# A change to a kernel

A Trainium2 kernel in raw Bass. Each change is traced through the code before it is run; then its result is given, and at the end why.

## The inputs

From the reference program:

~~~python
D_MODEL = 2048
BATCH = 1
SEQ = 512
DEPTH = 1
EXPAND = 2
D_MIX = EXPAND * D_MODEL
W_CONV = D_MIX // 2
W_ATTN = D_MIX - W_CONV
HEAD_DIM = 128
N_HEADS = W_ATTN // HEAD_DIM
CONV_WIDTH = 31
Q_BLOCK = 128
LN_EPS = 1e-5
DN_ALPHA = (2.0 * DEPTH) ** 0.25
DN_BETA = (8.0 * DEPTH) ** -0.25
SPLIT_SIZES = (
    W_CONV,
    W_CONV,
    W_CONV,
    W_ATTN,
    W_ATTN,
    W_ATTN,
    N_HEADS,
    W_ATTN,
)
D_IN = sum(SPLIT_SIZES)
kernel_name = "hybrid_conformer_conv_fox_attn_deepnorm"
_drawn_inputs = setup_inputs
def setup_inputs(seed: int = 0) -> dict:
    key = jax.random.key(seed)
    ks = jax.random.split(key, 12)
    x = jax.random.normal(ks[0], (BATCH, SEQ, D_MODEL), jnp.float32)
    w_in = jax.random.normal(ks[1], (D_MODEL, D_IN), jnp.float32) * D_MODEL ** -0.5
    b_small = 0.02 * jax.random.normal(ks[2], (D_IN,), jnp.float32)
    b_forget = 2.0 + 2.0 * jax.random.uniform(ks[3], (N_HEADS,), jnp.float32)
    f_off = sum(SPLIT_SIZES[:6])
    b_in = b_small.at[f_off:f_off + N_HEADS].set(b_forget)
    w_dw = jax.random.normal(ks[4], (CONV_WIDTH, W_CONV), jnp.float32) * CONV_WIDTH ** -0.5
    b_dw = 0.02 * jax.random.normal(ks[5], (W_CONV,), jnp.float32)
    g_conv_norm = 1.0 + 0.05 * jax.random.normal(ks[6], (W_CONV,), jnp.float32)
    b_conv_norm = 0.02 * jax.random.normal(ks[7], (W_CONV,), jnp.float32)
    w_out = jax.random.normal(ks[8], (D_MIX, D_MODEL), jnp.float32) * (D_MIX ** -0.5) * DN_BETA
    b_out = 0.02 * jax.random.normal(ks[9], (D_MODEL,), jnp.float32)
    g_post = 1.0 + 0.05 * jax.random.normal(ks[10], (D_MODEL,), jnp.float32)
    b_post = 0.02 * jax.random.normal(ks[11], (D_MODEL,), jnp.float32)
    return {"x": x, "w_in": w_in, "b_in": b_in, "w_dw": w_dw, "b_dw": b_dw,
            "g_conv_norm": g_conv_norm, "b_conv_norm": b_conv_norm,
            "w_out": w_out, "b_out": b_out, "g_post": g_post, "b_post": b_post}
def setup_inputs(seed=0):
    import zlib
    import numpy as np
    out = dict(_drawn_inputs(seed))
    spreads = {}
    factors = {'b_dw': 8.0, 'g_conv_norm': 7.41, 'b_conv_norm': 28.145, 'b_out': 3.336, 'b_post': 2.912}
    for name, (base, spread) in spreads.items():
        noise = np.random.default_rng([zlib.crc32(name.encode()), seed]).standard_normal(out[name].shape)
        drawn = base * np.exp(spread * noise) if base else spread * noise
        out[name] = __import__('jax').numpy.asarray(drawn.astype(out[name].dtype))
    for name, factor in factors.items():
        out[name] = (out[name] * factor).astype(out[name].dtype)
    return out
~~~

## The kernel

This version passes the check below. Parts that the changes do not touch are left out, as marked.

~~~python
import math
from contextlib import ExitStack
import concourse.bass as bass
from concourse import mybir
F32 = mybir.dt.float32
F32R = mybir.dt.float32r
ACT = mybir.ActivationFunctionType
ALU = mybir.AluOpType
P = 128
SEQ = 512
D = 2048
KT = D // P
HALF = KT // 2
NT = SEQ // P
HEADS = D // P
# ... lines 16 to 20 left out
TOK = SEQ // 2
# ... lines 22 to 26 left out
HEAD_GROUPS = 3 * HEADS
GROUPS = HEAD_GROUPS + HEADS // 2
UNITS = 7 * GROUPS
# ... lines 30 to 32 left out
SLOTS = 3
R1, R1_ODD, R2, R5, U_BANK, BANK_A, BANK_B, BANK_C = range(8)
# ... lines 35 to 40 left out
PR_AT = [P * i * (i + 1) // 2 for i in range(NT + 1)]
OUT_ORDER = (1, 7, 6, 5, 4, 3, 2)
OUT_UNITS = 7 * HEADS
OUT_RING = 5
OUT_PAIRS = OUT_UNITS // 2
# ... lines 46 to 54 stand in the diff
LOW_AT, F_WIDE = 32, 48
def slot_unit(g, s):
    if g == 0:
        return s if s < 2 else s - 1 if s > 2 else None
    if g == GROUPS:
        return UNITS if s == 2 else None
# ... lines 61 to 63 left out
UNIT_OF = {at(g, m): (g, m) for g in range(GROUPS) for m in ORDER}
# ... lines 65 to 77 left out
def out_n(u):
    return UNITS + u if u else UNITS - 1
def product_at(m):
    return HEADS * OUT_ORDER.index(m)
def build(nc, x, w_in, b_in, w_dw, b_dw, g_cn, b_cn, w_out, b_out, g_post, b_post, out, scratch):
    attn_dram = nc.dram_tensor("attn_rows_dram", (HEADS, P, SEQ), F32).ap()
    conv_dram = nc.dram_tensor("conv_rows_dram", (HEADS, P, SEQ), F32).ap()
# ... lines 85 to 87 left out
    with ctx:
        def sb(name, shape, dt=F32, where=ctx):
            return where.enter_context(nc.sbuf_tensor(name, shape, dt))
        def sem(name):
            return ctx.enter_context(nc.semaphore(name))
        over = ExitStack()
# ... lines 94 to 103 left out
        w_end = [None] * 6
        for h in range(2):
            w_end[h] = sb(f"w_end{h}", [P, 2, 1024], F32R, over)
            w_end[2 + h] = sb(f"w_end{2 + h}", [P, 2, 1024], F32R, over)
            sb(f"w_end_gap{h}", [P, D], F32, over)
            w_end[4 + h] = sb(f"w_end{4 + h}", [P, 2, 1024], F32R, over)
            sb(f"w_end_rest{h}", [P, 3, D], F32, over)
        over.close()
# ... lines 112 to 118 left out
        over.close()
        xh = sb("xh", [P, 7, HALF, TOK], F32R)
        xl = sb("xl", [P, 7, HALF, TOK], F32R)
        whl = sb("whl", [P, SLOTS, 2, 1024], F32R)
        over = ExitStack()
# ... lines 124 to 126 left out
        over.close()
        sb("raw_01234b", [P, OUT_RING, 1024], F32, over)
        gpost_b = sb("gpost_b", [P, D], F32, over)
        over.close()
        raw = sb("raw", [P, RING, 1024])
        over = ExitStack()
# ... lines 133 to 135 left out
        f_raw = sb("f_raw", [P, 2, HALF, HEADS], F32, over)
        f_sum = sb("f_sum", [P, HALF, HEADS], F32, over)
# ... lines 138 to 143 stand in the diff
        f_low = sb("f_low", [P, SEQ], F32, over)
        over.close()
        cin = sb("cin", [P, 4, SEQ], F32, over)
        sq_sum = sb("sq_sum", [P, SEQ], F32, over)
        th_z = sb("th_z", [P, 2, SEQ], F32, over)
        mean = sb("mean", [P, SEQ], F32, over)
        rstd = sb("rstd", [P, SEQ], F32, over)
# ... lines 151 to 158 stand in the diff
        vl = sb("vl", [P, SEQ], F32R)
        probs = sb("probs", [P, PR_AT[NT]])
        bpost_b = sb("bpost_b", [P, D], F32, over)
        over.close()
        tiles = sb("tiles", [P, 4, SEQ])
# ... lines 164 to 169 stand in the diff
        mask = sb("mask", [P, P])
        mean_w = sb("mean_w", [P, P])
# ... lines 172 to 188 left out
        ps = ctx.enter_context(nc.psum_tensor("ps", [P, 8, SEQ], F32))
# ... lines 190 to 193 left out
        fm, fcum = c_tiles[0:HEADS, 0, :], c_tiles[0:HEADS, 1, :]
        one_row = csum[0:HEADS, :]
# ... lines 196 to 202 stand in the diff
            g, m = UNIT_OF[n]
            return raw[:, ring(g, SOURCE[m]), :]
        def raw_out(u):
            return raw[:, u % OUT_RING, :]
        def w_high(n):
            return whl[:, n % SLOTS, 0, :]
        def w_low(n):
            return whl[:, n % SLOTS, 1, :]
# ... lines 211 to 222 stand in the diff
        def y_sum(v):
            k = 2 * (v % HALF)
            return ys[k // HALF][:, k % HALF:k % HALF + 2, :]
        def y_source(v):
# ... lines 227 to 232 left out
                return y_rows(yc, v, slice(TOK, SEQ))
            if m == 2:
# ... lines 235 to 242 stand in the diff
            return yc[j // 4][:, j % 4, :]
        def bias(table, kind, i):
# ... lines 245 to 254 left out
        cent_stored = [sem(f"cent_stored{n}") for n in range(4)]
# ... lines 256 to 266 left out
        xh_done, xl_done = sem("xh_done"), sem("xl_done")
        rows_turned, cols_done, taps_done = sem("rows_turned"), sem("cols_done"), sem("taps_done")
        fw_high, fw_vec, fw_done = sem("fw_high"), sem("fw_vec"), sem("fw_done")
        f_done, f_act, f_vec = sem("f_done"), sem("f_act"), sem("f_vec")
        high_done, low_done, unit_done = sem("high_done"), sem("low_done"), sem("unit_done")
        t1_done, t2_done = sem("t1_done"), sem("t2_done")
        p1_done, p5_done, nu1_done = sem("p1_done"), sem("p5_done"), sem("nu1_done")
        c11_done, c12_done, c21_done, c22_done = sem("c11_done"), sem("c12_done"), sem("c21_done"), sem("c22_done")
# ... lines 275 to 283 left out
        z1_tanh, z2_tanh, z1_done, z2_done = sem("z1_tanh"), sem("z2_tanh"), sem("z1_done"), sem("z2_done")
        cent_done, sq_done, sq_added = sem("cent_done"), sem("sq_done"), sem("sq_added")
        var_done, rstd_act, rstd_vec = sem("var_done"), sem("rstd_act"), sem("rstd_vec")
# ... lines 287 to 291 left out
        end_done, fin_vec, fin_act = sem("end_done"), sem("fin_vec"), sem("fin_act")
# ... lines 293 to 296 left out
        def _(sp):
# ... lines 298 to 360 left out
            def store_z2(g):
                j = 2 * (g - HEAD_GROUPS)
                sp.wait_ge(z2_done, g - HEAD_GROUPS + 1)
                sp.dma_start(z_dram[j + 1, :, :], tile_of(g, 1)).then_inc(z2_stored[g % 2], 16)
            def store_z1(g):
# ... lines 366 to 377 stand in the diff
            def load_x(q, dst, tokens, half):
# ... lines 379 to 399 left out
            for g in range(2, GROUPS):
                loads(g)
                copies(g)
                if g >= 4 and g % 3 == 1 and g <= HEAD_GROUPS + 1:
# ... lines 404 to 407 left out
                    if i:
                        sp.wait_ge(conv_done, i)
                        sp.dma_start(conv_dram[i - 1, :, :], c_tiles[:, (i - 1) % 2, :]).then_inc(c_stored[(i - 1) % 2], 16)
# ... lines 411 to 415 left out
                if g == HEAD_GROUPS + 3:
                    sp.wait_ge(conv_done, HEADS)
                    sp.dma_start(conv_dram[HEADS - 1, :, :], c_tiles[:, 1, :]).then_inc(c_stored[1], 16)
                    sp.wait_ge(c_stored[0], 8 * HEADS)
                    sp.wait_ge(c_stored[1], 8 * HEADS)
                    sp.wait_ge(pv_done, HEADS)
# ... lines 422 to 429 stand in the diff
                    sp.wait_ge(a_loaded[q], 16)
                sp.dma_start(ya[q][:, :, c], attn_dram[4 * q:4 * q + 4, :, c].rearrange("h p s -> p h s")) \
                  .then_inc(a_loaded[q], 16)
            def load_c(q):
                j = CONV_ORDER[4 * q]
                sp.dma_start(yc[q][:, :, :], conv_dram[j:j + 4, :, :].rearrange("h p s -> p h s")).then_inc(cin_loaded[q], 16)
# ... lines 436 to 442 left out
            g = GROUPS - 1
# ... lines 444 to 451 left out
            sp.wait_ge(unit_done, at(g, 1) + 1)
# ... lines 453 to 457 left out
            sp.wait_ge(unit_done, at(g, 2) + 1)
            load_a(0, 2)
            for n in range(4):
                sp.wait_ge(cent_stored[n], 64)
            sp.wait_ge(unit_done, at(g, 3) + 1)
# ... lines 463 to 469 left out
            for u in range(OUT_RING, OUT_UNITS):
                sp.wait_ge(low_done, out_n(u - OUT_RING) + 1)
# ... lines 472 to 476 left out
                if u in (13, 17):
                    sp.wait_ge(unit_done, at(g, 4) + 1)
# ... lines 479 to 600 left out
                    pool.wait_ge(rows_scaled, 2 * (t - 2) + h + 1)
                    repeat_row(res[t][:, c], b_post[c], bpost_added, True)
# ... lines 603 to 618 stand in the diff
                    out_high(n - UNITS if n > UNITS else 0)
                    return
                g, m = UNIT_OF[n]
                if m == 1:
                    act.wait_ge(block_in[B11][g % 2], parity(g))
                elif m == 2:
                    act.wait_ge(block_in[B21][g % 2], parity(g))
                elif m == 3:
                    act.wait_ge(block_in[B22][g % 2], parity(g))
                elif m == 4:
                    act.wait_ge(t4_in[g % 2], parity(g))
                elif m == 5:
                    act.wait_ge(t1_done, g + 1)
                elif m == 6:
                    act.wait_ge(t2_done, g + 1)
                else:
                    act.wait_ge(t3_in[g % 2], parity(g))
                if n >= 3:
                    act.wait_ge(unit_done, n - 2)
                nc.scalar.activation(w_high(n), source(n), ACT.Copy).then_inc(high_done, 1)
            def x_high(f):
                at_f = 4 * X_ORDER.index(f)
                for b in range(4):
                    act.wait_ge(xt_turned, X_BANKS if f == 2 else at_f + b + 1)
                    nc.scalar.activation(xh[:, f, 2 * b:2 * b + 2, :].rearrange("p k t -> p (k t)"), ps[:, x_bank(at_f + b), :],
# ... lines 644 to 663 left out
            nc.scalar.activation(cols[:, :], ps[:, R5, 0:7 * HEADS], ACT.Copy).then_inc(cols_done, 1)
            nc.scalar.activation(cn[:, :], ps[:, R5, P:P + 3 * HEADS], ACT.Copy).then_inc(cols_done, 1)
            nc.scalar.activation(hcn[:, :], ps[:, R5, P:P + 3 * HEADS], ACT.Copy, scale=0.5).then_inc(cols_done, 1)
            act.wait_ge(cols_done, 3)
            def forget(step):
                if step == 0:
                    act.wait_ge(f_done, 1)
                    nc.scalar.activation(f_low[0:HEADS, :], ps[LOW_AT:LOW_AT + HEADS, U_BANK, :], ACT.Copy).then_inc(f_act, 1)
                    return
                act.wait_ge(f_vec, 1)
                nc.scalar.activation(fa, fz, ACT.Abs).then_inc(f_act, 1)
                act.wait_ge(f_act, 2)
                nc.scalar.activation(fa, fa, ACT.Exp, scale=-1.0).then_inc(f_act, 1)
                act.wait_ge(f_act, 3)
                nc.scalar.activation(fa, fa, ACT.Ln, bias=one[0:HEADS, :]).then_inc(f_act, 1)
            def evict(g, s):
                if s == 1 and g < GROUPS:
                    (kind, i), _ = kinds_of(g)
                    act.wait_ge(unit_done, at(g, 1) + 1)
# ... lines 683 to 686 left out
                if s == 3 and g:
                    (kind, i), _ = kinds_of(g - 1)
                    act.wait_ge(unit_done, at(g - 1, 4) + 1)
                    nc.scalar.activation(tile_of(g - 1, 0)[:, TOK:SEQ], ps[:, (g - 1) % 2, 0:TOK], ACT.Identity,
                                         bias=bias(cols, kind, i)).then_inc(c21_done, 1)
                if s == 4:
                    _, (kind, i) = kinds_of(g)
                    act.wait_ge(unit_done, at(g, 5) + 1)
# ... lines 695 to 698 left out
                if s == 5:
                    _, (kind, i) = kinds_of(g)
                    act.wait_ge(unit_done, at(g, 6) + 1)
                    if g:
                        act.wait_ge(c12_done, g)
                    nc.scalar.activation(nu1[:, :], ps[:, g % 2, 0:TOK], ACT.Identity, bias=bias(cols, kind, i), scale=-1.0) \
                      .then_inc(nu1_done, 1)
            def attention(g, s):
                if g % 3 == 1 and g < HEAD_GROUPS:
                    i = g // 3
                    if s == 1:
                        if i:
                            act.wait_ge(pv_done, i)
                        act.wait_ge(c12_done, g)
# ... lines 713 to 717 left out
                if g % 3 == 2 and g < HEAD_GROUPS:
# ... lines 719 to 725 left out
                    if s == 2:
                        act.wait_ge(kl_done, i + 1)
                        act.wait_ge(c12_done, g)
# ... lines 729 to 735 left out
                    if s == 6:
                        act.wait_ge(v_turned, i + 1)
                        nc.scalar.activation(vh[:, :], ps[:, BANK_C, :], ACT.Copy).then_inc(vh_done, 1)
                if g % 3 == 0 and 0 < g <= HEAD_GROUPS:
                    i = g // 3 - 1
                    if s == 0:
                        act.wait_ge(p_turned, 3 * i + 1)
                        nc.scalar.activation(pth[:, 0:512], ps[:, BANK_A, :], ACT.Copy).then_inc(pth_done, 1)
                        act.wait_ge(p_turned, 3 * i + 2)
                        nc.scalar.activation(pth[:, 512:1024], ps[:, BANK_B, :], ACT.Copy).then_inc(pth_done, 1)
                    if s == 1:
                        act.wait_ge(c12_done, g)
# ... lines 748 to 750 left out
                    if s == 2:
                        act.wait_ge(p_turned, 3 * i + 3)
                        nc.scalar.activation(pth[:, 1024:PT_LEN], ps[:, BANK_C, 0:TOK], ACT.Copy).then_inc(pth_done, 1)
            def gates(g, s):
# ... lines 755 to 757 left out
                if s == 1:
                    act.wait_ge(c12_done, g)
                    act.wait_ge(c22_done, g)
                    if m > 1:
                        act.wait_ge(z2_done, m - 1)
# ... lines 763 to 765 left out
                if s == 4:
                    act.wait_ge(c21_done, g)
                    if m > 1:
                        act.wait_ge(z1_done, m - 1)
                    nc.scalar.activation(th_z[:, 0, :], tile_of(g - 1, 0), ACT.Tanh, scale=0.5).then_inc(z1_tanh, 1)
            def square(j):
# ... lines 772 to 777 stand in the diff
                    act.wait_ge(rstd_vec, 1)
                    nc.scalar.activation(root_tmp, var_row, ACT.Ln).then_inc(rstd_act, 1)
# ... lines 780 to 782 left out
            for g in range(GROUPS):
                for s in range(7):
                    n = slot_unit(g, s)
                    if n:
# ... lines 787 to 794 stand in the diff
                    if g == 0 and s == 4:
# ... lines 796 to 798 left out
                    if g == 0 and s == 6:
                        act.wait_ge(rows_turned, 2)
# ... lines 801 to 806 stand in the diff
                    if HEAD_GROUPS + 3 <= g < HEAD_GROUPS + 7 and s in (2, 4, 5):
# ... lines 808 to 810 left out
            def y_high(v):
                m, i = OUT_ORDER[v // HALF], v % HALF
# ... lines 813 to 822 stand in the diff
                    act.wait_ge(yc_done, HEADS)
                else:
                    act.wait_ge(y_summed, HALF * (7, 6, 5, 3).index(m) + i + 1)
                o = y_pair(yh, yh_end, v).rearrange("p (k t) -> p k t", k=2)
                nc.scalar.activation(o, y_source(v), ACT.Copy).then_inc(yh_done, 1)
            def finish_conv(j):
# ... lines 829 to 831 left out
                else:
                    act.wait_ge(low_done, UNITS - 1)
                    act.wait_ge(t3_in[(GROUPS - 1) % 2], parity(GROUPS - 1))
# ... lines 835 to 839 left out
            y_high(0)
            high(out_n(1))
            y_high(1)
            act.wait_ge(c12_done, GROUPS)
            act.wait_ge(c22_done, GROUPS)
            act.wait_ge(z2_done, GROUPS - 1 - HEAD_GROUPS)
            nc.scalar.activation(th_z[:, 1, :], tile_of(GROUPS - 1, 1), ACT.Tanh, scale=0.5).then_inc(z2_tanh, 1)
            high(out_n(2))
            evict(GROUPS, 3)
            act.wait_ge(c21_done, GROUPS)
            act.wait_ge(z1_done, GROUPS - 1 - HEAD_GROUPS)
            nc.scalar.activation(th_z[:, 0, :], tile_of(GROUPS - 1, 0), ACT.Tanh, scale=0.5).then_inc(z1_tanh, 1)
# ... lines 852 to 854 left out
            def scale_rows(t):
                act.wait_ge(fin_vec, INVERSE_AT[t - 2] + 4)
                for h in range(2):
                    act.wait_ge(scaled_done, 2 * (t - 2) + h + 1)
# ... lines 859 to 881 stand in the diff
        def _(pe):
# ... lines 883 to 886 left out
            def bank_of(g, m):
                return R2 if m == 2 else R5 if m in (3, 5) else g % 2
# ... lines 889 to 894 left out
            def unit(n):
# ... lines 896 to 898 left out
                elif m == 2 and g:
# ... lines 900 to 902 left out
                elif m == 4:
                    pe.wait_ge(c22_done, g + 1)
                elif m == 5:
                    if g:
                        pe.wait_ge(c12_done, g)
                    else:
                        pe.wait_ge(cols_done, 3)
                elif m == 6:
                    pe.wait_ge(p1_done, g + 1)
                elif m == 3:
                    pe.wait_ge(p5_done, g + 1)
# ... lines 914 to 920 stand in the diff
                        pe.wait_ge(xl_done, 4 * X_ORDER.index(FACTOR[m]) + k // 2 + 1)
                    last = product(n, k)
                    if (g, m) == (0, 5) and k % 2:
                        turn_x(X_ORDER[X_ORDER.index(FACTOR[m]) + 1], k // 2)
                last.then_inc(unit_done, 1)
            pe.wait_ge(const_done, 3)
            def turn_x(f, b):
                j = 4 * X_ORDER.index(f) + b
                if f in quarter and b % 2 == 0:
                    pe.wait_ge(x_loaded[quarter[f]][b // 2], 16)
                if f in made and b == 0:
# ... lines 932 to 937 stand in the diff
                        last = nc.tensor.transpose(ps[:, x_bank(j), o:o + P], x_rows_of[f][:, tile, P * k:P * (k + 1)],
                                                   ident[:, :])
                last.then_inc(xt_turned, 1)
            def f_terms(terms, first=False):
                for w, f, r in terms:
                    c = slice(TOK * r, TOK * (r + 1))
                    pe.wait_ge(xl_done, 4 * X_ORDER.index(f) + 4)
                    for k in range(HALF):
                        nc.tensor.matmul(ps[0:F_WIDE, U_BANK, c], f_w[:, w, k, :], xh[:, f, k, :],
                                         start=first and (w, k) == (0, 0), stop=False, skip_group_check=True)
                        last = nc.tensor.matmul(ps[0:HEADS, U_BANK, c], f_w[:, w, k, 0:HEADS], xl[:, f, k, :],
                                                start=False, stop=True, skip_group_check=True)
                return last
            quarter = {0: "11", 1: "12", 2: "22"}
            made = {3: ns1_done, 4: s2_done, 6: s4_done, 5: s3_done}
            for f in (0, 1):
                for b in range(4):
                    turn_x(f, b)
            pe.wait_ge(fw_done, 1)
            f_terms(((0, 0, 0), (2, 0, 1)), True)
            unit(0)
            def scores(i):
# ... lines 960 to 965 left out
                for b, o in ((3, ps[:, BANK_A, :]), (2, ps[:, BANK_B, 0:384]), (0, ps[:, BANK_B, 384:512]),
                             (1, ps[:, BANK_C, 0:TOK])):
                    m, c = slice(P * b, P * (b + 1)), slice(0, P * (b + 1))
                    last = mm3(o, qh[:, m], ql[:, m], kh[:, c], kl[:, c], b != 0)
                    if b != 2:
                        last.then_inc(scores_done, 1)
            def turn_v(i):
# ... lines 973 to 975 left out
                for b in range(NT):
                    last = nc.tensor.transpose(ps[:, BANK_C, P * b:P * (b + 1)], v[:, P * b:P * (b + 1)], ident[:, :])
                last.then_inc(v_turned, 1)
            def turn_p(i, j, bank, at_col):
                for b in range(j, NT):
                    o = at_col + P * (b - j)
                    last = nc.tensor.transpose(ps[:, bank, o:o + P], probs[:, PR_AT[b] + P * j:PR_AT[b] + P * (j + 1)],
                                               ident[:, :])
                return last
            def turn_p_ab(i):
                pe.wait_ge(probs_done, NT * (i + 1))
                turn_p(i, 0, BANK_A, 0).then_inc(p_turned, 1)
                turn_p(i, 1, BANK_B, 0)
                turn_p(i, 3, BANK_B, 384).then_inc(p_turned, 1)
            def turn_p_c(i):
                pe.wait_ge(vl_done, i + 1)
                turn_p(i, 2, BANK_C, 0).then_inc(p_turned, 1)
            def values(i):
                pe.wait_ge(ptl_done, 3 * (i + 1))
                for j in range(NT):
                    a, c = slice(P * j, P * (j + 1)), slice(PT_AT[j], PT_AT[j] + PT_N[j])
                    last = mm3(ps[:, BANK_A, P * j:SEQ], vh[:, a], vl[:, a], pth[:, c], ptl[:, c], j == 0)
                last.then_inc(pv_done, 1)
            for g in range(GROUPS):
                for s in range(7):
# ... lines 1001 to 1003 left out
                    if g == 0 and s == 1:
                        for b in range(4):
                            turn_x(3, b)
                        pe.wait_ge(rows_loaded, 16 * 5)
                        nc.tensor.transpose(ps[:, R5, 0:7 * HEADS], rows[0:7 * HEADS, 0:P], ident[0:7 * HEADS, 0:7 * HEADS])
# ... lines 1009 to 1027 stand in the diff
                        turn_v(g // 3)
                    if g < HEAD_GROUPS and g % 3 == 2 and s == 5:
# ... lines 1030 to 1034 left out
                    if g == HEAD_GROUPS + 2 and s == 4:
                        pe.wait_ge(csum_done, HEADS)
                        pe.wait_ge(ptl_done, 3 * HEADS)
                        nc.tensor.matmul(ps[:, BANK_B, :], mean_w[:, :], csum[:, :], start=True, stop=True) \
                          .then_inc(mean_done, 1)
                    if g == GROUPS - 1 and s == 2:
                        pe.wait_ge(sq_added, HEADS)
                        pe.wait_ge(mean_read, 1)
                        nc.tensor.matmul(ps[:, BANK_B, :], mean_w[:, :], sq_sum[:, :], start=True, stop=True) \
                          .then_inc(var_done, 1)
            def ready(u):
                pe.wait_ge(low_done, out_n(u) + 1)
                pe.wait_ge(yl_done, u // 2 + 1)
            def bank_free(m, n, g):
                if m == 1:
                    pe.wait_ge((conv_done, attn_done, rstd_vec, pv_done)[2 * n + g], (HEADS, HEADS, 1, HEADS)[2 * n + g])
                elif m == 7:
                    pe.wait_ge((c21_done, c21_done, c11_done, c12_done)[2 * n + g], GROUPS)
                elif m == 6:
                    pe.wait_ge(read_out[1], 2 * n + g + 1)
                elif m == 5:
                    pe.wait_ge(read_out[7], 2 * (2 * n + g + 1))
                elif m == 4:
                    pe.wait_ge(read_out[6], 2 * (2 * n + g + 1))
                elif m == 3:
                    pe.wait_ge(read_out[5], 2 * n + g + 1)
                elif m == 2:
                    pe.wait_ge(read_out[4], 2 * n + g + 1)
            def out_mm(u, n, g):
                m, k = OUT_ORDER[u // HEADS], u % HEADS
                if k == 0:
                    bank_free(m, n, g)
                o = TOK * (u % 2) + P * n
                a, c = slice(o, o + P), slice(SEQ * g, SEQ * (g + 1))
                v = u // 2
                return mm3(ps[:, out_bank(m, n, g), :], y_pair(yh, yh_end, v)[:, a], y_pair(yl, yl_end, v)[:, a],
                           out_w(u, 0)[:, c], out_w(u, 1)[:, c], k == 0 and m in (1, 7, 5, 2))
            def out_unit(u):
                ready(u)
                for n in range(2):
                    for g in range(2):
                        last = out_mm(u, n, g)
                last.then_inc(unit_done, 1)
            out_unit(0)
# ... lines 1079 to 1091 stand in the diff
            def low(n):
                dve.wait_ge(high_done, n + 1)
                if n in UNIT_OF:
                    vec.tensor_tensor(w_low(n), source(n), w_high(n), ALU.subtract).then_inc(low_done, 1)
                else:
                    u = n - UNITS if n > UNITS else 0
                    vec.tensor_tensor(out_w(u, 1), raw_out(u), out_w(u, 0), ALU.subtract).then_inc(low_done, 1)
# ... lines 1099 to 1114 left out
            def x_low(f):
# ... lines 1116 to 1118 left out
                for b in range(4):
# ... lines 1120 to 1122 left out
                    if f == 6:
                        vec.scalar_tensor_tensor(out=lo, in0=ps[:, x_bank(at_f + b), :], scalar=-1.0, in1=hi,
                                                 op0=ALU.mult, op1=ALU.subtract).then_inc(xl_done, 1)
                    else:
                        vec.tensor_tensor(lo, ps[:, x_bank(at_f + b), :], hi, ALU.subtract).then_inc(xl_done, 1)
# ... lines 1128 to 1154 left out
            def forget(step):
                if step == 0:
                    dve.wait_ge(f_act, 1)
                    dve.wait_ge(fbias_loaded, 16)
                    vec.scalar_tensor_tensor(out=fz, in0=ps[0:HEADS, U_BANK, :], scalar=fbias[:, :], in1=f_low[0:HEADS, :],
                                             op0=ALU.add, op1=ALU.add).then_inc(f_vec, 1)
                    return
                dve.wait_ge(f_act, 4)
                vec.scalar_tensor_tensor(out=fm, in0=fz, scalar=0.0, in1=fa, op0=ALU.min, op1=ALU.subtract) \
                   .then_inc(f_vec, 1)
                dve.wait_ge(vec_const, 4)
                dve.wait_ge(f_vec, 2)
                vec.tensor_tensor_scan(fcum, one_row, fm, 0.0, ALU.mult, ALU.add).then_inc(f_vec, 1)
                dve.wait_ge(f_vec, 3)
                vec.tensor_scalar(neg_cum[0:HEADS, :], fcum, -1.0 / SCALE, None, ALU.mult).then_inc(f_vec, 1)
                vec.memset(csum[:, :], 0.0).then_inc(vec_const, 1)
# ... lines 1171 to 1197 left out
            def evict(g, s):
                if s == 3 and g < GROUPS:
                    dve.wait_ge(p1_done, g + 1)
                    dve.wait_ge(unit_done, at(g, 2) + 1)
# ... lines 1202 to 1204 left out
                if s == 6 and g < GROUPS:
                    dve.wait_ge(nu1_done, g + 1)
                    dve.wait_ge(unit_done, at(g, 3) + 1)
# ... lines 1208 to 1215 left out
                    vec.tensor_tensor(tile_of(g, 1)[:, 0:TOK], nu1[:, :], ps[:, R5, 0:TOK], ALU.subtract).then_inc(c12_done, 1)
                if s == 0 and g:
                    dve.wait_ge(p5_done, g)
                    dve.wait_ge(unit_done, at(g - 1, 7) + 1)
                    vec.tensor_tensor(tile_of(g - 1, 1)[:, TOK:SEQ], p5[:, :], ps[:, (g - 1) % 2, 0:TOK], ALU.subtract) \
                       .then_inc(c22_done, 1)
            def attention(g, s):
# ... lines 1223 to 1251 left out
                if g % 3 == 0 and 0 < g <= HEAD_GROUPS:
                    i = g // 3 - 1
                    if s == 0:
                        dve.wait_ge(vh_done, i + 1)
                        vec.tensor_tensor(vl[:, :], ps[:, BANK_C, :], vh[:, :], ALU.subtract).then_inc(vl_done, 1)
# ... lines 1257 to 1281 left out
            def gates(g, s):
# ... lines 1283 to 1285 left out
                if s == 2:
                    dve.wait_ge(z2_tanh, m)
                    o = tile_of(g - 1, 1)
                    vec.scalar_tensor_tensor(out=o, in0=th_z[:, 1, :], scalar=1.0, in1=o, op0=ALU.add, op1=ALU.mult) \
                       .then_inc(z2_done, 1)
                if s == 5:
                    dve.wait_ge(z1_tanh, m)
                    o = tile_of(g - 1, 0)
                    vec.scalar_tensor_tensor(out=o, in0=th_z[:, 0, :], scalar=1.0, in1=o, op0=ALU.add, op1=ALU.mult) \
                       .then_inc(z1_done, 1)
            def center(j):
                dve.wait_ge(mean_read, 1)
                dve.wait_ge(cin_loaded[j % 4], 16 * (j // 4 + 1))
                o = cin[:, j % 4, :]
                vec.tensor_tensor(o, o, mean[:, :], ALU.subtract).then_inc(cent_done, 1)
            def root():
                dve.wait_ge(var_done, 1)
                vec.tensor_scalar(var_row, ps[:, BANK_B, :], LN_EPS, None, ALU.add).then_inc(rstd_vec, 1)
# ... lines 1304 to 1312 left out
            def y_low(v):
                dve.wait_ge(yh_done, v + 1)
                o = y_pair(yl, yl_end, v).rearrange("p (k t) -> p k t", k=2)
                hi = y_pair(yh, yh_end, v).rearrange("p (k t) -> p k t", k=2)
                vec.tensor_tensor(o, y_source(v), hi, ALU.subtract).then_inc(yl_done, 1)
            dve.wait_ge(cols_done, 3)
            for g in range(GROUPS):
                for s in range(7):
# ... lines 1321 to 1324 left out
                    if n is not None:
                        if n:
                            low(n + 2)
# ... lines 1328 to 1331 left out
                        if n == 1:
# ... lines 1333 to 1344 stand in the diff
                    gated_head(g, s)
# ... lines 1346 to 1348 left out
                    if g == GROUPS - 1 and s == 3:
                        root()
                    if g == GROUPS - 1 and s == 6:
                        y_low(0)
            def sum_y(v):
                m, i = OUT_ORDER[v // HALF], v % HALF
                first, last = slice(0, TOK), slice(TOK, SEQ)
                if m == 7:
                    dve.wait_ge(a_loaded[i // 2], 32)
                    vec.tensor_tensor(y_sum(v), y_rows(ya, v, first), y_rows(ya, v, last), ALU.subtract).then_inc(y_summed, 1)
                elif m == 5:
                    dve.wait_ge(yc_done, HEADS)
                    o = y_rows(ya, v, last)
                    vec.tensor_tensor(o, y_rows(yc, v, last), o, ALU.subtract).then_inc(y_summed, 1)
                else:
# ... lines 1364 to 1366 left out
                    vec.scalar_tensor_tensor(out=o, in0=o, scalar=-1.0, in1=y_rows(yc, v, last if m == 6 else first),
# ... lines 1368 to 1373 left out
            def gated(j):
# ... lines 1375 to 1379 left out
                if j < 4:
                    dve.wait_ge(z1_done, GROUPS - HEAD_GROUPS)
                    dve.wait_ge(z2_done, GROUPS - HEAD_GROUPS)
# ... lines 1383 to 1397 left out
            def product_done(m):
                dve.wait_ge(unit_done, out_n(product_at(m) + HEADS - 1) + 1)
            def results(u):
                if u in (18, 20, 22, 24):
# ... lines 1402 to 1409 stand in the diff
                if 49 <= u < 57:
                    n, g = divmod((u - 49) // 2, 2)
# ... lines 1412 to 1417 left out
                if u in (65, 66, 67, 68):
                    n, g = divmod(u - 65, 2)
# ... lines 1420 to 1422 left out
                if u in (82, 83, 84, 85):
                    n, g = divmod(u - 82, 2)
# ... lines 1425 to 1427 left out
                if u in (97, 98, 99, 100):
                    n, g = divmod(u - 97, 2)
# ... lines 1430 to 1476 left out
            evict(GROUPS, 0)
            low(out_n(1))
            y_low(1)
# ... lines 1480 to 1486 stand in the diff
                    sum_y((u + 3) // 2)
                if u == 1:
                    gates(GROUPS, 5)
# ... lines 1490 to 1505 stand in the diff
                for g in range(2):
                    dve.wait_ge(end_done, 2 * t + g + 1)
# ... lines 1508 to 1537 left out
~~~

## The check

Each version is built for the chip and then run in the instruction-level simulator with its race detector on. The run must end, and the outputs must be finite and agree with the reference within bounds. A version can fail by a data race, a semaphore race, a deadlock, NaN or inf, wrong values, a read of memory that it has not written, or a refusal by the build. The simulator fills memory that was never written with NaN and refuses most reads of bytes that still belong to an earlier tile.

## Change 1, to the kernel above

~~~diff
--- before.py
+++ after.py
@@ -46,9 +46,11 @@
 T1, T2, T3, T4 = range(4)
 SUM_OF = {5: T1, 6: T2, 7: T3, 4: T4}
 CONV_ORDER = (12, 13, 14, 15, 0, 1, 2, 3, 4, 5, 6, 7, 8, 9, 10, 11)
-NORM_AT = (4, 6, 8, 10, 12, 14, 17, 20, 23, 26, 29, 32, 34, 36, 38, 40)
-END = 8
+NORM_AT = (4, 6, 8, 10, 12, 14, 16, 19, 22, 24, 27, 30, 32, 34, 36, 38)
+END = 6
 E0 = OUT_UNITS - END
+FOUR = 5
+AHEAD = 3
 MOMENTS_AT, INVERSE_AT = (0, 2, 12, 18), (4, 8, 14, 20)
 X_ORDER = (0, 1, 3, 4, 6, 5, 2)
 X_BANKS = 4 * len(X_ORDER)
@@ -138,6 +140,9 @@
         sb("probs_rest", [P, 2 * SEQ + PR_AT[NT] - 4 * HALF * F_WIDE - 3 * HALF * HEADS], F32, over)
         xs1 = sb("xs1", [P, 2, 1024], F32, over)
         over.close()
+        sb("parts_b", [P, 2048], F32, over)
+        whl_more = sb("whl_more", [P, 2, 1024], F32R, over)
+        over.close()
         sb("parts_a", [P, 2 * PT_LEN], F32, over)
         f_tmp = sb("f_tmp", [P, 2, SEQ], F32, over)
         neg_cum = sb("neg_cum", [P, SEQ], F32, over)
@@ -151,8 +156,6 @@
         over.close()
         yh = sb("yh", [P, 2, SEQ], F32R, over)
         yl = sb("yl", [P, 2, SEQ], F32R, over)
-        yh_end = sb("yh_end", [P, 2, SEQ], F32R, over)
-        yl_end = sb("yl_end", [P, 2, SEQ], F32R, over)
         over.close()
         parts = sb("parts", [P, 2 * PT_LEN], F32R)
         vh = sb("vh", [P, SEQ], F32R)
@@ -164,6 +167,9 @@
         p1 = sb("p1", [P, TOK])
         p5 = sb("p5", [P, TOK])
         nu1 = sb("nu1", [P, TOK])
+        yh_end = sb("yh_end", [P, SEQ], F32R, over)
+        yl_end = sb("yl_end", [P, SEQ], F32R, over)
+        over.close()
         c_tiles = sb("c_tiles", [P, 2, SEQ])
         csum = sb("csum", [P, SEQ])
         ident = sb("ident", [P, P])
@@ -196,7 +202,7 @@
         x_rows_of = {0: x11, 1: x12, 3: xs1, 4: x21, 6: x12, 5: x11, 2: x22}
         var_row, root_tmp = c_tiles[:, 0, :], csum[:, :]
         def x_bank(j):
-            return (BANK_A, BANK_B, BANK_C, R1_ODD)[j % 4]
+            return R5 if j == X_BANKS - 1 else (BANK_A, BANK_B, BANK_C, R1_ODD)[j % 4]
         def tile_of(g, f):
             return tiles[:, 2 * (g % 2) + f, :]
         def source(n):
@@ -211,12 +217,12 @@
         def z_slot(j):
             return tiles[:, j % 4, :]
         def out_w(u, low):
-            q = u - E0
-            if q < 0:
+            if u >= E0:
+                return w_end[u - E0][:, low, :]
+            if u < FOUR:
                 return whl[:, out_n(u) % SLOTS, low, :]
-            if q < 6:
-                return w_end[q][:, low, :]
-            return whl[:, (UNITS + E0 + q - 6) % SLOTS, low, :]
+            slot = (3, 1, 2, 0)[(u - FOUR) % 4]
+            return whl_more[:, low, :] if slot == 3 else whl[:, slot, low, :]
         def y_rows(where, v, c):
             k = 2 * (v % HALF)
             return where[k // 4][:, k % 4:k % 4 + 2, c]
@@ -235,8 +241,7 @@
                 return y_rows(yc, v, slice(0, TOK))
             return y_sum(v)
         def y_pair(ring_y, end, v):
-            last = v - E0 // 2
-            return end[:, last, :] if 0 <= last < 2 else ring_y[:, v % 2, :]
+            return end[:, :] if v == E0 // 2 else ring_y[:, v % 2, :]
         def out_bank(m, n, g):
             return (0 if m in (7, 5, 3) else 4) + 2 * n + g
         def yc_tile(j):
@@ -366,12 +371,8 @@
                 j = 2 * (g - HEAD_GROUPS)
                 sp.wait_ge(z1_done, g - HEAD_GROUPS + 1)
                 sp.dma_start(z_dram[j, :, :], tile_of(g, 0)).then_inc(z1_stored[g % 2], 16)
-            def store_cent(j):
-                sp.wait_ge(cent_done, j + 1)
-                sp.dma_start(conv_dram[j, :, :], cin[:, j % 4, :]).then_inc(cent_stored[j % 4], 16)
             def load_cin(j):
                 if j >= 4:
-                    store_cent(j - 4)
                     sp.wait_ge(sq_done, j - 3)
                     sp.wait_ge(cent_stored[j % 4], 16 * (j // 4))
                 sp.dma_start(cin[:, j % 4, :], conv_dram[j, :, :]).then_inc(cin_loaded[j % 4], 16)
@@ -422,8 +423,6 @@
                 if HEAD_GROUPS + 3 <= g < HEAD_GROUPS + 7:
                     for j in range(4 * (g - HEAD_GROUPS - 3), 4 * (g - HEAD_GROUPS - 2)):
                         load_cin(j)
-            for j in range(HEADS - 4, HEADS):
-                store_cent(j)
             def load_a(half, q):
                 c = slice(TOK * half, TOK * (half + 1))
                 if half:
@@ -603,16 +602,19 @@
         @block.scalar
         def _(act):
             def out_high(u):
-                q = u - E0
                 act.wait_ge(out_in[u % OUT_RING], 16 * (u // OUT_RING + 1))
-                if q < 0:
+                if u < FOUR:
                     act.wait_ge(unit_done, out_n(u) - 2)
-                elif q < 4:
+                elif u == FOUR:
+                    act.wait_ge(z1_done, GROUPS - HEAD_GROUPS)
+                    act.wait_ge(z2_done, GROUPS - HEAD_GROUPS)
+                    act.wait_ge(var_done, 1)
+                elif u < E0:
+                    act.wait_ge(unit_done, out_n(u) - 3)
+                elif u < E0 + 4:
                     act.wait_ge(yl_done, product_at(4) // 2)
-                elif q < 6:
+                else:
                     act.wait_ge(yl_done, product_at(2) // 2)
-                else:
-                    act.wait_ge(unit_done, UNITS + E0 + q - 8)
                 nc.scalar.activation(out_w(u, 0), raw_out(u), ACT.Copy).then_inc(high_done, 1)
             def high(n):
                 if n not in UNIT_OF:
@@ -772,6 +774,7 @@
                 act.wait_ge(cent_done, j + 1)
                 if j >= 2:
                     act.wait_ge(sq_added, j - 1)
+                nc.scalar.dma_start(conv_dram[j, :, :], cin[:, j % 4, :]).then_inc(cent_stored[j % 4], 16)
                 nc.scalar.activation(c_tiles[:, j % 2, :], cin[:, j % 4, :], ACT.Square).then_inc(sq_done, 1)
             def root(step):
                 if step == 0:
@@ -787,8 +790,8 @@
                         high(n + 2)
                     if n == 0:
                         x_high(4)
-                    if (g, s) in ((0, 6), (1, 1)):
-                        forget(g)
+                    if (g, s) == (0, 6):
+                        forget(0)
                     evict(g, s)
                     if g == 0 and s == 1:
                         x_high(6)
@@ -801,6 +804,7 @@
                         nc.scalar.activation(taps[:, :, :].rearrange("p a b -> p (a b)"), ps[:, R2, 0:HEADS * TAPS],
                                              ACT.Copy, scale=0.5).then_inc(taps_done, 1)
                         x_high(2)
+                        forget(1)
                     if g == HEAD_GROUPS + 2 and s == 6:
                         act.wait_ge(mean_done, 1)
                         nc.scalar.activation(mean[:, :], ps[:, BANK_B, :], ACT.Copy).then_inc(mean_read, 1)
@@ -813,10 +817,8 @@
                 if v < 2:
                     for n in range(4):
                         act.wait_ge(cent_stored[n], 64)
-                elif v < E0 // 2:
+                elif v != E0 // 2:
                     act.wait_ge(unit_done, out_n(2 * v - 3) + 1)
-                elif v >= E0 // 2 + 2:
-                    act.wait_ge(unit_done, out_n(2 * v - 7) + 1)
                 if m == 1:
                     act.wait_ge(a_loaded[i // 2], 16)
                 elif m in (4, 2):
@@ -859,23 +861,30 @@
                     r = res[t][:, 1024 * h:1024 * (h + 1)]
                     nc.scalar.activation(r, r, ACT.Copy, scale=rs[:, t - 2:t - 1]).then_inc(rows_scaled, 1)
             for u in range(1, E0):
-                high(out_n(u + 2))
+                if u + AHEAD < OUT_UNITS:
+                    if u == 2:
+                        high(out_n(u + 2))
+                    if u >= 2:
+                        high(out_n(u + AHEAD))
+                    else:
+                        high(out_n(u + 2))
                 if u % 2 == 0:
                     y_high(u // 2 + 1)
                 if u in (1, 2):
                     root(u - 1)
                 for j in range(HEADS):
-                    if u == NORM_AT[j] + 1:
+                    if u == NORM_AT[j] + 2:
                         finish_conv(j)
                 if u == 90:
                     deviation(0)
                     deviation(1)
                 if u in (93, 96):
                     scale_rows(2 if u == 93 else 3)
-            for u in range(E0 + 2, OUT_UNITS):
-                high(out_n(u))
-                if u % 2 == 0:
-                    y_high(u // 2)
+            for v in range(E0 // 2 + 1, OUT_PAIRS):
+                y_high(v)
+                if E0 + AHEAD <= 2 * v:
+                    high(out_n(2 * v))
+                high(out_n(2 * v + 1))
             deviation(2)
             deviation(3)
         @block.tensor
@@ -914,7 +923,9 @@
                 elif m == 7:
                     pe.wait_ge(nu1_done, g + 1)
                 pe.wait_ge(low_done, n + 1)
-                if g == 1 and m == 1:
+                if g == 1 and m in (1, 5):
+                    pe.wait_ge(xl_done, X_BANKS if m == 5 else X_BANKS - 4)
+                if (g, m) == (0, 4):
                     pe.wait_ge(xl_done, X_BANKS)
                 for k in range(HALF):
                     if g == 0 and m != 4 and k % 2 == 0:
@@ -932,6 +943,8 @@
                     pe.wait_ge(made[f], 1)
                 if j >= 4:
                     pe.wait_ge(xl_done, j - 3)
+                if x_bank(j) == R5:
+                    pe.wait_ge(c12_done, 1)
                 for kk in range(2):
                     for tile in range(2):
                         o, k = TOK * kk + P * tile, 2 * b + kk
@@ -1009,19 +1022,22 @@
                         nc.tensor.transpose(ps[:, R5, P:P + 3 * HEADS], rows[0:3 * HEADS, P:2 * P],
                                             ident[0:3 * HEADS, 0:3 * HEADS]).then_inc(rows_turned, 1)
                         f_terms(((1, 1, 0),))
-                    if g == 0 and s in (3, 4, 5):
+                    if g == 0 and s in (3, 4):
                         for b in range(4):
-                            turn_x((6, 5, 2)[s - 3], b)
+                            turn_x((6, 5)[s - 3], b)
                     if g == 0 and s == 3:
                         f_terms(((1, 3, 1),))
                     if g == 0 and s == 5:
+                        f_terms(((3, 5, 1),)).then_inc(f_done, 1)
+                        for b in range(3):
+                            turn_x(2, b)
                         pe.wait_ge(dw_loaded, 16)
                         pe.wait_ge(c11_done, 1)
                         for c in range(HEADS):
                             last = nc.tensor.transpose(ps[:, R2, TAPS * c:TAPS * (c + 1)],
                                                        dw_rows[0:TAPS, P * c:P * (c + 1)], ident[0:TAPS, 0:TAPS])
                         last.then_inc(rows_turned, 1)
-                        f_terms(((3, 5, 1),)).then_inc(f_done, 1)
+                        turn_x(2, 3)
                     if g < HEAD_GROUPS and g % 3 == 1 and s == 6:
                         scores(g // 3)
                     if g < HEAD_GROUPS and g % 3 == 2 and s == 4:
@@ -1079,13 +1095,16 @@
             unit(UNITS)
             for u in range(1, E0):
                 out_unit(u)
-            for n in range(2):
+            for u in range(E0, OUT_UNITS):
+                ready(u)
                 for g in range(2):
-                    for u in range(E0, OUT_UNITS):
-                        if n == 0 and g == 0:
-                            ready(u)
-                        last = out_mm(u, n, g)
-                    last.then_inc(end_done, 1)
+                    last = out_mm(u, 0, g)
+                    if u == OUT_UNITS - 1:
+                        last.then_inc(end_done, 1)
+            for g in range(2):
+                for u in range(E0, OUT_UNITS):
+                    last = out_mm(u, 1, g)
+                last.then_inc(end_done, 1)
         @block.vector
         def _(dve):
             vec = nc.vector
@@ -1333,12 +1352,13 @@
                             x_low(6)
                     if s == 5 and g < GROUPS - 1:
                         sum_1(g + 1)
-                    if g == 1 and s in (0, 2):
-                        forget(s)
+                    if (g, s) == (1, 1):
+                        forget(1)
                     evict(g, s)
                     if g == 0 and s == 4:
                         x_low(5)
                     if g == 0 and s == 6:
+                        forget(0)
                         x_low(2)
                     attention(g, s)
                     conv(i, count - before)
@@ -1402,8 +1422,8 @@
                     n, g = divmod((u - 18) // 2, 2)
                     product_done(1)
                     first_product(1, n, g, n, 0, ALU.add)
-                if u in (44, 45, 46, 47):
-                    n, g = divmod(u - 44, 2)
+                if u in (42, 43, 44, 45):
+                    n, g = divmod(u - 42, 2)
                     product_done(7)
                     first_product(7, n, g, 2 + n, 0, ALU.add)
                     first_product(7, n, g, 2 + n, 1, ALU.subtract)
@@ -1480,7 +1500,10 @@
             gates(GROUPS, 2)
             low(out_n(2))
             for u in range(1, E0):
-                low(out_n(u + 2))
+                if u <= 2:
+                    low(out_n(u + 2))
+                if u >= 2:
+                    low(out_n(u + AHEAD))
                 if u % 2 == 0:
                     y_low(u // 2 + 1)
                 elif OUT_ORDER[(u + 3) // HEADS] in (7, 6, 5, 3):
@@ -1490,16 +1513,17 @@
                 if u == 3:
                     root_end()
                 for j in range(HEADS):
-                    if u == NORM_AT[j] + 2:
+                    if u == NORM_AT[j] + 3:
                         gated(j)
                     if u == NORM_AT[j]:
                         norm(j)
                 results(u)
                 early_rows(u)
-            for u in range(E0 + 2, OUT_UNITS):
-                low(out_n(u))
-                if u % 2 == 0:
-                    y_low(u // 2)
+            for v in range(E0 // 2 + 1, OUT_PAIRS):
+                y_low(v)
+                if E0 + AHEAD <= 2 * v:
+                    low(out_n(2 * v))
+                low(out_n(2 * v + 1))
             dve.wait_ge(bout_added, 32 * NT)
             for e in (2, 3):
                 t = e - 2
~~~

### Trace

1. Hunks in order.
- Constants: `NORM_AT` shifted, `END` 8 to 6 (E0 104 to 106), new `FOUR`, `AHEAD`.
- New `whl_more`, overlaid 2048 floats into the `parts` area.
- `yh_end`, `yl_end` shrink to [P, SEQ] and move to an overlay after `nu1`.
- `x_bank(27)` becomes R5.
- `out_w`: four weight slots for 5 <= u < 106, `w_end` for u >= 106.
- `y_pair`: end buffer only for v = 53.
- `store_cent` moves from SP to ACT inside `square`; semaphores `cent_stored`.
- `out_high`: new waits.
- ACT `forget` 0 and 1 both at (0, 6).
- `y_high`: one wait for all v except 53.
- ACT and DVE out loops run `AHEAD`; new tail loops over v.
- PE `unit`, `turn_x`: `xl_done`, `c12_done` waits; `f_done` earlier.
- PE tail reordered; DVE `forget`, `results`, `gated` moved.

2. Slots. UNITS = 7 * 56 = 392, and `out_n(u) % 3` = (2 + u) % 3. So u = 1..4 use slots 0, 1, 2, 0. From u = 5: slots 3, 1, 2, 0, repeating. u = 6 reuses slot 1 of u = 2 and waits `unit_done >= out_n(6) - 3` = 395. The PE order is `out_unit(0)`, `unit(UNITS)`, `out_unit(1)`, so unit u ends at `out_n(u) + 1`, and 395 is u = 2 finished. u = 7 waits 396 (u = 3), u = 8 waits 397 (u = 4), u = 105 waits 494 (u = 101). u = 4 takes the branch `u < E0` and waits 393, which is `unit(UNITS)`. Its slot 0 was last read by `out_unit(1)`, which ends at 394. Is the write of `out_w(4, 0)` unordered with those matmuls?

3. ACT order for u = 4. The loop gives: u = 1: `high(out_n(3))`, `root(0)`; u = 2: `high(out_n(4))`, `high(out_n(5))`, `y_high(2)`. `y_high(2)` waits `out_n(1) + 1` = 394, but it comes after `high(out_n(4))`. Rechecking the branch: `FOUR = 5`, so `u < FOUR` holds for u = 4, and step 2 took the wrong branch. The wait is `out_n(4) - 2` = 394, which is `out_unit(1)` finished. That line closes the question.

4. `high_done` and `low_done` counts. ACT issues highs 3, 4, 5, then u + 3 up to 108 at u = 105. The tail runs v = 54: `109 <= 108` is false, so high 109; v = 55: highs 110, 111. Each index appears once and in order. DVE issues lows 3; 4, 5; up to 108; then 109, 110, 111, the same sequence, so `high_done >= n + 1` names the right copy.

5. `whl_more` first write (u = 5). It covers floats 2048 to 4096 from the start of `parts`. With `PT_LEN` = 1280 (1024 plus 256 in the `pth` copies), `parts` is 2560 floats, then `vh` 512, `vl` 512, then the first 512 of `probs`. The `cin` overlay has `cin` 0..2048, `sq_sum` 2048..2560, `th_z` 2560..3584, `mean` 3584..4096, `rstd` from 4096. `yh`, `yl` take 0..2048. The waits match: `var_done` covers the matmul reading `sq_sum`, `z1_done`/`z2_done >= 8` cover the DVE reads of `th_z`. `mean` is read by `center`, ordered through `cent_done`, which ACT waited in `square(15)`. `rstd` lies outside. DVE gives the eighth `z1_done` at u = 1 `gates(GROUPS, 5)`, after `low(out_n(3))`, which ACT has already fed: no cycle.

6. y ring in the tail. v = 53 uses the end buffer. v = 54 reuses slot 0 of v = 52 and waits `out_n(105) + 1` = 498, the last `unit_done` increment (`out_unit(105)`), reachable. v = 55 reuses slot 1 and waits `unit_done >= out_n(2 * 55 - 3) + 1` = `out_n(107) + 1` = 392 + 107 + 1 = 500. Can `unit_done` reach 500?

7. Increments of `unit_done`. `unit(n)` and `out_unit(u)` each add 1. The total is 392 for the main units plus `out_unit(0)` (393 after `unit(UNITS)`, as step 2 counted), then u = 1..105 add 105, ending at 498. The tail loops `for u in range(E0, OUT_UNITS)` call `out_mm` directly and increment only `end_done`. The passing code agrees with this ceiling: its largest wait was v = 55, `out_n(2 * 55 - 7) + 1` = `out_n(103) + 1`, the last `out_unit` with E0 = 104. That branch was deleted, and `elif v != E0 // 2` now sends v = 55 to a count of 500 against a maximum of 498. The tail loop `range(E0 // 2 + 1, OUT_PAIRS)` = 54, 55 does call `y_high(55)`. ACT blocks there for ever. `yh_done` stays at 55, DVE blocks in `y_low(55)` on `yh_done >= 56`, and PE blocks in `ready(110)` on `low_done >= 503`. No engine can raise `unit_done` again.

8. Earlier places: group 0. `f_done` now comes at PE s = 5 before `turn_x(2, 0..2)`, needing `xl_done >= 24` from DVE `x_low(5)` at s = 4. ACT at (0, 6) runs `forget(0)` (needs `f_done`), `x_high(2)` (waits `xt_turned >= 28`), `forget(1)` (needs `f_vec >= 1`). PE `turn_x(2, 3)` waits `c12_done >= 1`. DVE gives it in `evict(0, 6)`, which needs `nu1_done` and `unit_done >= at(0, 3) + 1`, and comes before `forget(0)` and `x_low(2)`. `slot_unit(0, s)` puts n = 4 at s = 5 and n = 5 at s = 6. Whether unit (0, 3) is issued before the s = 5 block depends on `at` and `ORDER`, which are left out. The ACT evicts (m = 5 at s = 4, m = 6 at s = 5) and DVE's m = 3 at s = 6 suggest engines trail PE by a slot, so no cycle is shown.

9. R5 as x bank. The transpose into R5 follows DVE's read of R5 through `c12_done`. The next writer, unit (1, 5), waits `xl_done >= 28`, after both the ACT and DVE reads. Unit (1, 1) on R1_ODD waits 24; j = 23 is now its last x use, so 24 suffices.

10. The moved store. The ACT DMA reads `cin` after `cent_done >= j + 1`; SP's reload waits `cent_stored >= 16 * (j // 4)`, and each semaphore has one store in flight, as "DMA: Bandwidth & Descriptors" in the Trainium skill asks. Each reaches 64.

11. Remaining places. `yh_end`, `yl_end` overlay `c_tiles`; by v = 53 its last printed uses are long past. The bodies of `norm`, `finish_conv`, `gated` and `first_product` are mostly left out, so the shifted `NORM_AT` cannot be checked. The last `gated` is at u = 41, and `yc_done >= 16` is first needed by `sum_y(24)` at u = 45, in order.

12. Weighing. The wait for 500 on a semaphore that tops out at 498 is certain on every schedule. A race in unprinted parts of steps 8 and 11 would be met earlier but is only possible, and a cycle in step 8 would be the same failure. The forecast is a hang in `y_high(55)`.

Verdict before the run: it deadlocks (chance of passing: 3 in 100).

### Result

The version deadlocked.

~~~text
DeadlockException: Deadlock detected!
simulate(): machine quiescent with 8 timeline(s) still parked — deadlock:
  Core 0: ACT is stuck at I-5104 (EventSemaphore, just before kernel.py:829): unit_done (Sem187) is 498 and must be >= 500. Everything found on this core that adds to it has run; PE I-17843 (Matmult, kernel.py:895) is the last in program order.
  Core 0: DVE is stuck at I-22177 (TensorTensor, kernel.py:1336): yh_done (Sem235) is 55 and must be >= 56. ACT I-5105 (Activation, kernel.py:829) would add 1, but comes 1 instruction after I-5104, where ACT is stuck.
  Core 0: SP is stuck at I-1272 (DMACopy, kernel.py:495): row_done (Sem255) is 0 and must be >= 1. DVE I-22208 (TensorScalarPtr, kernel.py:1544) would add 1, but comes 17 instructions after I-22177, where DVE is stuck; 3 more instructions would add to it.
  Core 0: PE is stuck at I-17877 (EventSemaphore, just before kernel.py:893): low_done (Sem186) is 502 and must be >= 503. DVE I-22179 (TensorTensor, kernel.py:1117) would add 1, but comes 1 instruction after I-22177, where DVE is stuck; 1 more instruction would add to it.
  Core 0: PL is stuck at I-22251 (EventSemaphore, just after kernel.py:581): barrier_Pool_Activation_PE_DVE_SP_gather (Sem96) is 0 and must be >= 4. ACT I-22242 (Drain, just after kernel.py:856) would add 1, but comes 9 instructions after I-5104, where ACT is stuck; 3 more instructions would add to it.
~~~

## Trying a fix

Step 7 found this fault. The message confirms it: ACT stands before `y_high(55)` with `unit_done` at 498 and 500 wanted; DVE's `yh_done` 55 of 56 and PE's `low_done` 502 of 503 follow. The repair must cap the wait at `out_n(E0 - 1) + 1`, which also covers v = 51.

~~~diff
--- before.py
+++ after.py
@@ -819,5 +819,5 @@
                         act.wait_ge(cent_stored[n], 64)
                 elif v != E0 // 2:
-                    act.wait_ge(unit_done, out_n(2 * v - 3) + 1)
+                    act.wait_ge(unit_done, out_n(min(2 * v - 3, E0 - 1)) + 1)
                 if m == 1:
                     act.wait_ge(a_loaded[i // 2], 16)
~~~

For v = 54 and v = 55 the wait is now 498, the highest count `out_unit` gives. Ring slot 1 was last read for v = 51 by units 102 and 103, which end at 496, so its reuse is ordered; all earlier pairs keep their counts. Highs and lows 110 and 111 can then follow, and PE reaches `end_done`. The risk is a fault that the hang hid in the final row work, mostly left out, or in the reordered matmul tail. A pass is likely. Chance of passing: 87 in 100.

The patched version passed the check.

The passing run confirms that 498 can be reached and that the tail then ends. It does not test the chip, where the patched version was not run. The patch cures the fault. For v = 55 a wait for 496 would do, but ACT has already waited for 498 at v = 54, so the cap adds no order and gives up no part of the change. The try says that the repair "must cap the wait", which is too strict: a branch of its own for v = 55 that waits for 496 would mend the fault too.

## Why change 1 failed

A wait must name a count that its semaphore's increments reach. The rule comes from the code: the PE tail calls `out_mm` directly and raises only `end_done`. Before the change the late pairs had their own branch with `2 * v - 7`, which kept their counts in reach. A chip would hang too (not run): the Trainium skill, "Debugging Trainium Hangs", lists unsatisfiable semaphore waits as a cause of hangs.

The trace in hindsight. Steps 6 and 7 decided it. Step 2 was false in "u = 4 takes the branch `u < E0` and waits 393": u = 4 takes `u < FOUR` and waits 394, as step 3 corrected. Step 1's "one wait for all v except 53" was also too wide: v = 0 and 1 keep the `v < 2` branch and wait on `cent_stored`. Step 11 named too late a first need in "first needed by `sum_y(24)` at u = 45": `sum_y(23)` at u = 43 already reads the last two tiles of `yc`, through `y_rows(yc, v, ...)`. That is still after the last `gated` at u = 41. Step 8 rested on the left-out `at` and `ORDER`, step 5 on an inferred `PT_LEN`, step 11 on left-out bodies. The run reached the tail, so group 0 has no cycle, and the patched version keeps those lines and passed in the simulator.

To carry over. When the boundary between a counted loop and an uncounted tail moves, or two wait branches are merged, compute the wait value for the last index and compare it with the total number of increments of that semaphore.
